# A change to a kernel

A Trainium2 kernel in raw Bass. Each change is traced through the code before it is run; then its result is given, and at the end why.

## The inputs

From the reference program:

~~~python
D_MODEL = 1024
BATCH = 1
SEQ = 512
DEPTH = 2
DEC_BATCH = 8
DEC_SEQ = 1
PAST_LEN = 2048
PAGE_SIZE = 128
N_MIXERS = 2
N_GMLP = (DEPTH + 1) // 2
N_ATT = DEPTH // 2
CHUNK = 128
GMLP_WIDTH = 2 * D_MODEL
GMLP_GROUPS = 8
GMLP_GROUP_DIM = GMLP_WIDTH // GMLP_GROUPS
N_HEADS = 16
HEAD_DIM = D_MODEL // N_HEADS
N_KV_HEADS = 4
GROUP = N_HEADS // N_KV_HEADS
IDX_HEADS = 8
IDX_DIM = 64
TOPK_MAX = 256
Q_BLOCK = 128
ROPE_THETA = 10000.0
IDX_SCALE = (IDX_DIM ** -0.5) * (IDX_HEADS ** -0.5)
ATT_SIZES = (N_HEADS * HEAD_DIM, N_KV_HEADS * HEAD_DIM, N_KV_HEADS * HEAD_DIM,
             IDX_HEADS * IDX_DIM, IDX_DIM, IDX_HEADS)
ATT_PROJ = sum(ATT_SIZES)
PEER_HEADS = 8
N_KEYS = 128
N_EXPERTS = N_KEYS * N_KEYS
PEER_TOPK = 16
PEER_KEY_DIM = 256
PEER_HALF = PEER_KEY_DIM // 2
PEER_BLOCK = 128
EPS = 1e-6
kernel_name = "gmlp_dsa_peer_hybrid_step"
~~~

The reference program's inputs, by name, type and shape:

~~~text
x_prompt: float32 [1, 512, 1024]
x_sample: float32 [8, 1, 1024]
cache_k: float32 [1, 160, 128, 4, 64]
cache_v: float32 [1, 160, 128, 4, 64]
cache_idx_k: float32 [1, 160, 128, 64]
page_table: int32 [8, 16]
norm_mix_g: float32 [2, 1024]
norm_ffn_g: float32 [2, 1024]
gmlp_w_in: float32 [1, 1024, 4096]
gmlp_v_g: float32 [1, 2048]
gmlp_w_s: float32 [1, 8, 128, 128]
gmlp_b_s: float32 [1, 8, 128]
gmlp_w_out: float32 [1, 2048, 1024]
att_w_in: float32 [1, 1024, 2120]
att_q_norm_g: float32 [1, 64]
att_k_norm_g: float32 [1, 64]
att_idx_k_norm_g: float32 [1, 64]
att_w_out: float32 [1, 1024, 1024]
peer_w_q: float32 [2, 1024, 2048]
peer_sub_k1: float32 [2, 128, 128]
peer_sub_k2: float32 [2, 128, 128]
peer_u: float32 [2, 16384, 1024]
peer_v: float32 [2, 16384, 1024]
~~~

## The kernel

This version passes the check below. Parts that the changes do not touch are left out, as marked.

~~~python
import math
from contextlib import ExitStack
import numpy as np
import concourse.bass as bass
from concourse import mybir
F32 = mybir.dt.float32
F32R = mybir.dt.float32r
BF16 = mybir.dt.bfloat16
U32 = mybir.dt.uint32
I32 = mybir.dt.int32
ALU = mybir.AluOpType
ACT = mybir.ActivationFunctionType
AX = mybir.AxisListType.X
P = 128
D = 1024
KC = D // P
TP, TS = 512, 8
T = TP + TS
HT = T // 2
# ... lines 20 to 25 left out
NHEAD, NKV, HD, IH = 16, 4, 64, 8
# ... lines 27 to 34 left out
LOW = -3.0e38
PHASES = [("v_in", VT), ("u_in", VT), ("w_out", VT), ("q0", HTN), ("s0", NK), ("y0", NK),
          ("att", 20), ("ao", 8), ("q1", HTN), ("s1", NK), ("y1", NK)]
BASE = {}
# ... lines 39 to 51 left out
        self.at = 0
    def up(self, by=1):
        self.at = self.at + by
        return by
# ... lines 56 to 60 left out
PAST, PAGES, NPOOL = 2048, 16, 160
SK = PAST + 1
UNIT = 4
NU = PAGES // UNIT
# ... lines 65 to 70 stand in the diff
    stop_slab = N_SLABS if layers == 2 else BASE["att"]
    es = ExitStack()
    with es:
        def sem(name):
            return es.enter_context(nc.semaphore(name))
        START = 16512
        def at(name, shape, dt, offset):
            assert offset + int(np.prod(shape[1:])) * mybir.dt.size(dt) <= 212800, (name, offset)
            return nc.alloc_sbuf_tensor_at(name, shape, dt, offset=START + offset)
        place = [0]
        def sb(name, shape, dt=F32):
# ... lines 82 to 85 left out
        h_at = place[0]
# ... lines 87 to 92 left out
        ident = sb("ident", [P, P])
# ... lines 94 to 99 left out
        rstd = sb("rstd", [P, T])
        top = place[0]
        def region(start=None):
            p = [top if start is None else start]
            def take(name, shape, dt=F32):
                t = at(name, shape, dt, p[0])
                p[0] += (int(np.prod(shape[1:])) * mybir.dt.size(dt) + 31) // 32 * 32
                take.end = p[0]
                return t
            take.end = p[0]
            return take
        take = region()
# ... lines 112 to 131 left out
        take = region()
# ... lines 133 to 147 left out
        row = take("row", [P, 2, PH, TOPK], U32)
# ... lines 149 to 154 left out
        HG = TG // 2
# ... lines 156 to 160 left out
        take = region()
# ... lines 162 to 165 left out
        end_y = take.end
        take = region()
        kiT = take("kiT", [P, T])
# ... lines 169 to 175 stand in the diff
        qA = take("qA", [P, 8, T])
        wi_tok = take("wi_tok", [P, 4, IH])
        mx = take("mx", [P, 64])
        nmx = take("nmx", [P, 64])
# ... lines 180 to 186 stand in the diff
        sinT = take("sinT", [P, T])
        rot = take("rot", [P, P])
# ... lines 189 to 195 stand in the diff
        after_tiles = take.end
        again_take = region(t_at)
        prob = [again_take(f"prob{r}", [P, 512]) for r in range(2)]
# ... lines 199 to 205 stand in the diff
        again = take("again", [P, 3])
# ... lines 207 to 226 stand in the diff
        gate_d = [nc.dram_tensor(f"gate_d{l}", [NG, P, NK, TG], F32).ap() for l in range(2)]
        raw_loaded = [sem(f"raw_loaded{r}") for r in range(4)]
        hi_done, lo_done, slab_done = sem("hi_done"), sem("lo_done"), sem("slab_done")
# ... lines 230 to 242 left out
        dve_step, act_step = sem("dve_step"), sem("act_step")
# ... lines 244 to 259 left out
        prep_done, prep_taken = sem("prep_done"), sem("prep_taken")
# ... lines 261 to 274 stand in the diff
        kv_out = sem("kv_out")
# ... lines 276 to 282 stand in the diff
                sp.dma_start(raw[r][:], a["slabs"][n].rearrange("p (c m) -> p c m", c=KC)).then_inc(
                    raw_loaded[r], 16)
            sp.dma_start(x[:], a["xT"]).then_inc(loaded, 16)
            for r in range(4):
                load(r, r)
            def next_load(q, r):
                sp.wait_ge(hi_done, q * 4 + (r - 3))
                sp.wait_ge(lo_done, q * 4 + (r - 3))
# ... lines 291 to 295 left out
            def peer_loads(l, last):
# ... lines 297 to 312 left out
                for b in range(4):
                    steps(12)
                    q1 = done[0] // 4
                    with sp.Fori(q1, q1 + P // HG // 4, 1) as q:
                        for r in range(4):
                            step(q, r)
                            if r % 2:
                                half = q * 4 + (b * P // HG - 4 * q1 + r + H0)
# ... lines 321 to 323 left out
                store_gates(NG - 1, 0, 2 * (H0 + TP // HG) + 4)
                steps(NK - done[0])
                loads(BASE[f"s{l}"] + NK + 4, last)
            def page(b, u, j):
                return sp.value_load(table[0:1, bass.ds(b * PAGES + u * UNIT + j, 1)], min_val=0, max_val=NPOOL - 1)
            loads(4, BASE["s0"] + 4)
            peer_loads(0, min(stop_slab, BASE["ao"] + 4))
# ... lines 331 to 354 stand in the diff
        @block.tensor
        def _(pe):
            def slab(n, r, par, m_hi, m_lo, start=True, stop=True, free=None):
# ... lines 358 to 361 left out
                for c in range(KC):
# ... lines 363 to 433 left out
            def peer(l):
# ... lines 435 to 484 left out
                base = BASE[f"y{l}"]
# ... lines 486 to 497 left out
            def attention():
                base = BASE["att"]
# ... lines 500 to 529 left out
                for b in range(4):
                    pe.transpose(misc[:, 2, b * IH:(b + 1) * IH], wiT[0:IH, b * P:(b + 1) * P], ident[0:IH, 0:IH])
                pe.matmul(misc[0:HD, 3, 0:TS], sel8[:], wiT[0:IH, TP:T], start=True, stop=True).then_inc(prep_done, 1)
                for j in range(2):
                    for b, (t0, w) in enumerate(BLOCK):
                        bank = misc[0:w, j, b * P:(b + 1) * P] if b < 4 else acc[0:w, 0, 0, j * P:(j + 1) * P]
# ... lines 536 to 588 stand in the diff
                    if i >= 2:
                        pe.wait_ge(log_taken, i - 1)
                    pe.matmul(acc[:, 0, i % 2, 0:(b + 1) * P], qA[p0:p0 + HD, h // 2, b * P:(b + 1) * P],
                              kT2[p0:p0 + HD, h // 4, 0:(b + 1) * P], start=True, stop=True).then_inc(log_done, 1)
                def turn(i):
                    b, h = divmod(i, NHEAD)
# ... lines 595 to 603 left out
                def pv(i):
# ... lines 605 to 608 left out
                    for k in range(b + 1):
                        last = pe.matmul(misc[:, i % 2, 0:HD], probT[i % 2][:, k, :],
                                         v_tok[:, k, (h // 4) * HD:(h // 4 + 1) * HD], start=k == 0, stop=k == b)
                    last.then_inc(pv_done, 1)
                for b in range(4):
                    for h in range(NHEAD + 2):
                        i = b * NHEAD + h
                        if h < NHEAD:
                            log_of(i)
                        if 1 <= h <= NHEAD:
# ... lines 619 to 624 stand in the diff
                        last = pe.transpose(acc[:, 1, k // 4, (k % 4) * P:(k % 4 + 1) * P], o_tok[:, k * P:(k + 1) * P],
# ... lines 626 to 665 stand in the diff
            peer(0)
# ... lines 667 to 674 left out
        def _(act):
# ... lines 676 to 760 left out
            def peer(l):
# ... lines 762 to 785 left out
                for b, (t0, w) in enumerate(BLOCK):
# ... lines 787 to 802 left out
                    if b < 4:
                        C0 = b * P // TG
                        q1 = done[0] // 4
                        with act.Fori(q1, q1 + P // HG // 4, 1) as q:
                            for r in range(4):
# ... lines 808 to 811 left out
                                half = q * 4 + (C0 * 2 - 4 * q1 + r + H0)
# ... lines 813 to 854 left out
            def attention():
                base = BASE["att"]
# ... lines 857 to 875 left out
                act.dma_start(outs["kiT"], kiT[0:HD]).then_inc(kv_out, 16)
                act.wait_ge(prep_done, 2)
                act.activation(v_tok[:, 0:4, :].rearrange("p b (j f) -> p j b f", j=2),
# ... lines 879 to 901 stand in the diff
                    act.wait_ge(nmx_done, i + 1)
                    act.activation(prob[i % 2][:, 0:n], prob[i % 2][:, 0:n], ACT.Exp, bias=nmx[:, i:i + 1],
                                   scale=HD ** -0.5, accum_out=psums[:, i:i + 1]).then_inc(exp_done, 1)
                def take_turned(i):
                    b = i // NHEAD
# ... lines 907 to 909 left out
                    act.activation(probT[i % 2][:, 0:b + 1, :], acc[:, 1, i % 2, 0:(b + 1) * P].rearrange(
                        "p (k t) -> p k t", t=P), ACT.Copy).then_inc(pT_done, 1)
                for b in range(4):
                    for h in range(NHEAD + 1):
                        i = b * NHEAD + h
                        if h < NHEAD:
# ... lines 916 to 918 left out
                    for k in range(2):
# ... lines 920 to 940 stand in the diff
                act.wait_ge(act_step, step.at)
                act.activation(h_hi[:, :, TP:T], oS[:], ACT.Copy).then_inc(oS_done, 1)
                plain("ao")
            peer(0)
# ... lines 945 to 951 stand in the diff
# ... lines 952 to 956 left out
        def _(dve):
# ... lines 958 to 1178 left out
            def attention():
                base = BASE["att"]
# ... lines 1181 to 1216 left out
                for s in range(20):
# ... lines 1218 to 1220 left out
                    src = acc[:, par, :, 0:HT]
# ... lines 1222 to 1233 left out
                    if kind not in ROPED:
                        dve.tensor_copy(halves(dest[kind](j)), src).then_inc(acc_free_dve, 1)
# ... lines 1236 to 1238 left out
                dve.wait_ge(rope_done, 20)
# ... lines 1240 to 1248 stand in the diff
                                    qA[odd * HD:(odd + 1) * HD, h // 2, TP:T]).then_inc(dve_step, step.up())
                for p in range(2):
                    for kk in range(2):
                        dve.tensor_copy(knew[kk * HD:(kk + 1) * HD, p, :],
                                        kT2[kk * HD:(kk + 1) * HD, 2 * p + kk, TP:T]).then_inc(dve_step, step.up())
                dve.wait_ge(dve_step, step.at)
                dve.sem_inc(qM_ready, 1)
# ... lines 1256 to 1265 stand in the diff
                    dve.wait_ge(relu_done, i + 1)
                    if h:
                        dve.wait_ge(idx_added, i)
                        dve.scalar_tensor_tensor(idxs[:, b, 0:n], relu[i % 2][:, 0:n], wi_tok[:, b, h:h + 1],
                                                 idxs[:, b, 0:n], ALU.mult, ALU.add).then_inc(idx_added, 1)
                    else:
                        dve.tensor_scalar(idxs[:, b, 0:n], relu[i % 2][:, 0:n], wi_tok[:, b, h:h + 1], None,
                                          ALU.mult).then_inc(idx_added, 1)
                dve.wait_ge(idx_added, 3 * IH)
# ... lines 1275 to 1278 left out
                for _ in range(KEEP_P // 8):
                    for b in range(1, 4):
                        dve.max(m8[:, b - 1, :], idxs[:, b, 0:(b + 1) * P]).then_inc(dve_step, step.up())
                    dve.wait_ge(dve_step, step.at)
                    for b in range(1, 4):
                        keys = idxs[:, b, 0:(b + 1) * P]
                        dve.match_replace(keys, m8[:, b - 1, :], keys, LOW).then_inc(dve_step, step.up())
                    dve.wait_ge(dve_step, step.at)
                for b in range(1, 4):
                    keys = idxs[:, b, 0:(b + 1) * P]
# ... lines 1289 to 1298 stand in the diff
                    dve.wait_ge(log_done, i + 1)
                    if i >= 2:
                        dve.wait_ge(ptr_done, i - 1)
                    dve.tensor_tensor_reduce(out=prob[i % 2][:, 0:n], in0=acc[:, 0, i % 2, 0:n], in1=idxs[:, b, 0:n],
                                             scale=1.0, scalar=LOW, op0=ALU.add, op1=ALU.max,
                                             accum_out=mx[:, i:i + 1]).then_inc(log_taken, 1)
                    dve.wait_ge(log_taken, i + 1)
                    dve.tensor_scalar(nmx[:, i:i + 1], mx[:, i:i + 1], -(HD ** -0.5), None, ALU.mult).then_inc(
# ... lines 1307 to 1315 left out
                for b in range(4):
# ... lines 1317 to 1324 left out
                    for k in range(2):
                        dve.wait_ge(oT_hi, 2 * b + k + 1)
                        part = h_hi[:, 4 * k:4 * k + 4, b * P:(b + 1) * P]
# ... lines 1328 to 1357 stand in the diff
                for m in range(8):
                    dve.wait_ge(slab_done, BASE["ao"] + m + 1)
                    dve.tensor_tensor(halves(x[:, m, :]), halves(x[:, m, :]), acc[:, m % 2, :, 0:HT], ALU.add).then_inc(
# ... lines 1361 to 1371 left out
        def _(pool):
# ... lines 1373 to 1389 left out
            def peer(l):
# ... lines 1391 to 1393 left out
                def gate_low(half, t0, par, first=False):
                    shape = [P, HG, P]
# ... lines 1396 to 1457 left out
def rotary():
    f = np.float32
    half = HD // 2
# ... lines 1461 to 1467 left out
def layout(i, layers=2):
# ... lines 1469 to 1481 left out
    keys = np.stack([np.asarray(i[n])[l].T for l in range(2) for n in ("peer_sub_k1", "peer_sub_k2")], 1)
    gains = np.stack([np.asarray(i[n])[l].reshape(KC, P).T for l in range(2) for n in ("norm_mix_g", "norm_ffn_g")], 1)
    s, t = np.arange(P)[:, None], np.arange(P)[None, :]
    arrays = {
# ... lines 1486 to 1492 left out
        "mbias": np.asarray(i["gmlp_b_s"])[0].reshape(-1),
        "wsT": ws.transpose(2, 0, 1),
        "wdiag": np.broadcast_to(ws[:, 0, 0][None, :, None], (TS, GROUPS, TS)),
        "wcaus": (s <= t).astype(f),
        "weye": np.eye(TS, dtype=f),
        "subk": keys,
    }
# ... lines 1500 to 1507 stand in the diff
            "again": g,
# ... lines 1509 to 1519 stand in the diff
    import concourse.bacc as bacc
# ... lines 1521 to 1523 left out
    a = {n: nc.dram_tensor(f"{n}_in", v.shape, mybir.dt.from_np(v.dtype), kind="ExternalInput").ap()
# ... lines 1525 to 1534 left out
~~~

## The check

Each version is built for the chip and then run in the instruction-level simulator with its race detector on. The run must end, and the outputs must be finite and agree with the reference within bounds. A version can fail by a data race, a semaphore race, a deadlock, NaN or inf, wrong values, a read of memory that it has not written, or a refusal by the build. The simulator fills memory that was never written with NaN and refuses most reads of bytes that still belong to an earlier tile.

## Change 1, to the kernel above

~~~diff
--- before.py
+++ after.py
@@ -65,6 +65,9 @@
 UK = UNIT * P
 IDX_SCALE = (HD ** -0.5) * (IH ** -0.5)
 KEEP_P, KEEP_S = 128, 256
+LANES = P // TS
+DIGITS = 32 // 4 + 3
+STEPS = NU * TS
 OUT = -1.0e30
 def build(nc, a, outs, layers=2):
     LAST_L = layers - 1
@@ -169,7 +172,6 @@
         wiT = take("wiT", [P, T])
         qi_at = take.end
         qiT = take("qiT", [P, 4, T])
-        score8 = at("score8", [TS, SK], F32, qi_at)
         kT2 = take("kT2", [P, NKV, T])
         vA = take("vA", [P, 2, T])
         v_tok = take("v_tok", [P, NB, 2 * P])
@@ -180,7 +182,7 @@
         psums = take("psums", [P, 64])
         rinv = take("rinv", [P, 64])
         m8 = take("m8", [P, 3, 8])
-        qiM = take("qiM", [HD, TS * (HD + 8)])
+        qiM = take("qiM", [P, TS * (HD + 8)])
         assert take.end >= sq_at + 4 * KC * T
         t_at = take.end
         cosT = take("cosT", [P, T])
@@ -189,7 +191,7 @@
         headones = take("headones", [P, P])
         traw = [take(f"traw{r}", [P, T]) for r in range(2)]
         sqh = [take(f"sqh{r}", [P, T]) for r in range(2)]
-        ra = take("ra", [P, T])
+        ra = rstd
         rb = take("rb", [P, T])
         ms_h = take("ms_h", [P, T])
         rms_h = take("rms_h", [P, T])
@@ -199,7 +201,7 @@
         probT = [again_take(f"probT{r}", [P, 4, P]) for r in range(2)]
         o_tok = again_take("o_tok", [P, D])
         pT_s = again_take("pT_s", [P, PAGES, P])
-        assert again_take.end <= after_tiles
+        take = region(max(after_tiles, again_take.end))
         relu = prob
         idxs = take("idxs", [P, 4, 512])
         cbias = take("cbias", [P, P])
@@ -207,20 +209,35 @@
         sel8 = take("sel8", [8, HD])
         e64 = take("e64", [HD, TS])
         e8 = take("e8", [P, TS])
-        e8T = take("e8T", [TS, P])
-        wiB = take("wiB", [HD, TS])
+        lanes = take("lanes", [P, 11], U32)
+        lane_step = take("lane_step", [P, 3])
+        lane_sum = take("lane_sum", [P, P])
+        digit = take("digit", [P, 1], U32)
+        bits = take("bits", [P, 1], U32)
+        trial = take("trial", [P, 1], U32)
+        flip = take("flip", [P, 1], U32)
+        limit = take("limit", [P, 1], U32)
+        hit = take("hit", [P, 1])
+        count = take("count", [P, 1])
+        need = take("need", [P, 1])
+        cutoff = take("cutoff", [P, 2])
         knew = take("knew", [P, 2, TS])
         pnew = take("pnew", [P, TS])
         pnewT = take("pnewT", [TS, P])
         oS = take("oS", [P, 8, TS])
         smx = take("smx", [P, 4])
         table = take("table", [1, TS * PAGES], I32)
-        unit = [take(f"unit{r}", [P, 2, UK]) for r in range(4)]
+        unit = [take(f"unit{r}", [P, UNIT, 2 * P + HD]) for r in range(4)]
         qM = take("qM", [P, 2, TS * (P + 16)])
-        logits_at = take.end
         logits = take("logits", [P, SK])
-        relu_s = at("relu_s", [HD, SK], F32, logits_at)
-        end_a = take.end
+        h_take = region(h_at)
+        relu_s = h_take("relu_s", [HD, SK])
+        score = h_take("score", [P, SK])
+        behind = h_take("behind", [P, SK])
+        wiB = h_take("wiB", [HD, TS, LANES])
+        passed = h_take("passed", [P, SK], BF16)
+        tied = at("tied", [P, SK], F32, h_at)
+        assert h_take.end <= h_at + 2 * 4 * KC * T
         acc = es.enter_context(nc.psum_tensor("acc", [P, 2, 2, 512], F32))
         misc = es.enter_context(nc.psum_tensor("misc", [P, 4, 512], F32))
         act_d = [nc.dram_tensor(f"act_d{l}", [NK, P, T], F32).ap() for l in range(2)]
@@ -261,14 +278,14 @@
         idx_done, relu_done, idx_added = sem("idx_done"), sem("relu_done"), sem("idx_added")
         unit_loaded = [sem(f"unit_loaded{r}") for r in range(4)]
         unit_used = sem("unit_used")
-        s_idx_done, s_relu_done = sem("s_idx_done"), sem("s_relu_done")
+        s_new_done, s_relu_done = sem("s_new_done"), sem("s_relu_done")
         s_score_done, s_score_taken = sem("s_score_done"), sem("s_score_taken")
-        s_log_done, s_log_taken = sem("s_log_done"), sem("s_log_taken")
+        s_log_taken = sem("s_log_taken")
         log_done, log_taken, nmx_done = sem("log_done"), sem("log_taken"), sem("nmx_done")
         exp_done, ptr_done, pT_done, pv_done = sem("exp_done"), sem("ptr_done"), sem("pT_done"), sem("pv_done")
         o_done, oT_done, oT_hi, oT_lo = sem("o_done"), sem("oT_done"), sem("oT_hi"), sem("oT_lo")
-        mask_ready, bias_done, bias_taken = sem("mask_ready"), sem("bias_done"), sem("bias_taken")
-        s_top = sem("s_top")
+        hit_ready, behind_loaded = sem("hit_ready"), sem("behind_loaded")
+        digit_done = sem("digit_done")
         s_max_done, s_exp_done, s_prob_done = sem("s_max_done"), sem("s_exp_done"), sem("s_prob_done")
         s_ptr_done, s_pT_done = sem("s_ptr_done"), sem("s_pT_done")
         s_pv_done, oS_done = sem("s_pv_done"), sem("oS_done")
@@ -276,7 +293,7 @@
         vout = sem("vout")
         block = es.enter_context(nc.Block())
         N_CONST = 11
-        N_ATT = 11
+        N_ATT = 13
         @block.sync
         def _(sp):
             def load(n, r):
@@ -331,24 +348,16 @@
             if layers == 2:
                 sp.wait_ge(att_loaded, 16 * N_ATT)
                 with sp.Fori(0, NU, 1) as u:
-                    for b in range(TS):
-                        r = b % 4
+                    for b in range(0, TS, 2):
                         sp.wait_ge(unit_used, u * TS + (b + 1))
                         for j in range(UNIT):
-                            sp.dma_start(unit[r][0:HD, 0, j * P:(j + 1) * P],
-                                         a["cikT"][bass.ds(page(b, u, j), 1)].squeeze(0)).then_inc(unit_loaded[r], 16)
-                with sp.Fori(0, NU, 1) as u:
-                    for b in range(TS):
-                        r = b % 4
-                        sp.wait_ge(unit_used, u * TS + (NU * TS + b + 1))
-                        for j in range(UNIT):
-                            sp.dma_start(unit[r][:, :, j * P:(j + 1) * P],
-                                         a["ckT"][bass.ds(page(b, u, j), 1)].squeeze(0)).then_inc(unit_loaded[r], 16)
+                            sp.dma_start(unit[b % 4][:, j, :], a["ck"][bass.ds(page(b, u, j), 1)].squeeze(0)).then_inc(
+                                unit_loaded[b % 4], 16)
                 with sp.Fori(0, TS, 1) as b:
                     for u in range(NU):
-                        sp.wait_ge(unit_used, b * NU + (2 * NU * TS + u + 1))
+                        sp.wait_ge(unit_used, b * NU + (STEPS + u + 1))
                         for j in range(UNIT):
-                            sp.dma_start(unit[u][:].rearrange("p a (b f) -> p (a b) f", f=2 * P)[:, j, :],
+                            sp.dma_start(unit[u][:, j, 0:2 * P],
                                          a["cv"][bass.ds(page(b, u, j), 1)].squeeze(0)).then_inc(unit_loaded[u], 16)
                 loads(BASE["ao"] + 4, BASE["s1"] + 4)
                 peer_loads(1, N_SLABS)
@@ -536,53 +545,83 @@
                         last = pe.transpose(bank, vA[:, j, t0:t0 + w], ident[:])
                 last.then_inc(prep_done, 1)
                 pe.wait_ge(prep_taken, 2)
-                for i in range(3 * IH):
+                def index_of(i):
                     b, h = 1 + i // IH, i % IH
                     p0 = (h % 2) * HD
                     if i >= 2:
                         pe.wait_ge(relu_done, i - 1)
-                    pe.matmul(misc[:, 2 + i % 2, 0:(b + 1) * P], qiT[p0:p0 + HD, h // 2, b * P:(b + 1) * P],
+                    pe.matmul(acc[:, 0, i % 2, 0:(b + 1) * P], qiT[p0:p0 + HD, h // 2, b * P:(b + 1) * P],
                               kiT[p0:p0 + HD, 0:(b + 1) * P], start=True, stop=True).then_inc(idx_done, 1)
-                pe.wait_ge(relu_done, 3 * IH)
                 pe.wait_ge(qM_ready, 1)
-                for u in range(NU):
-                    if u >= 2:
+                for k in range(STEPS):
+                    u, b = divmod(k, TS)
+                    r = b % 4
+                    if k < IH:
+                        for i in range(3):
+                            index_of(3 * k + i)
+                    if b == 0 and u >= 2:
                         pe.wait_ge(s_relu_done, u - 1)
-                    for b in range(TS):
-                        r = b % 4
-                        pe.wait_ge(unit_loaded[r], 16 * UNIT * (2 * u + b // 4 + 1))
-                        last = pe.matmul(misc[0:HD, 2 + u % 2, :], qiM[:, b * HD:(b + 1) * HD], unit[r][0:HD, 0, :],
-                                         start=b == 0, stop=b == TS - 1)
-                        last.then_inc(unit_used, 1)
+                        pe.wait_ge(s_log_taken, u - 1)
+                    pe.wait_ge(unit_loaded[r], 16 * UNIT * (2 * u + b // 4 + 1))
+                    for half in range(2):
+                        rows = slice(half * HD, (half + 1) * HD)
+                        pe.matmul(acc[0:HD, 1, u % 2, :].rearrange("p (j x) -> p j x", j=UNIT)[:, :, rows],
+                                  qiM[rows, b * HD:(b + 1) * HD], unit[r][rows, :, 2 * P:2 * P + HD],
+                                  start=b == 0, stop=b == TS - 1)
+                    for p in range(2):
+                        last = pe.matmul(misc[:, 2 + u % 2, :].rearrange("p (j x) -> p j x", j=UNIT),
+                                         qM[:, p, b * P:(b + 1) * P], unit[r][:, :, p * P:(p + 1) * P],
+                                         start=b == 0 and p == 0, stop=b == TS - 1 and p == 1)
+                    last.then_inc(unit_used, 1)
                 pe.wait_ge(s_relu_done, NU - 1)
+                pe.wait_ge(s_log_taken, NU - 1)
                 for b in range(TS):
-                    last = pe.matmul(misc[0:HD, 2, 0:1], qiM[:, b * HD:(b + 1) * HD], kiT[0:HD, TP + b:TP + b + 1],
-                                     start=b == 0, stop=b == TS - 1)
-                last.then_inc(s_idx_done, 1)
+                    pe.matmul(acc[0:HD, 1, 0, 0:1], qiM[0:HD, b * HD:(b + 1) * HD], kiT[0:HD, TP + b:TP + b + 1],
+                              start=b == 0, stop=b == TS - 1)
+                    for p in range(2):
+                        last = pe.matmul(misc[:, 2, 0:1], qM[:, p, b * P:(b + 1) * P], knew[:, p, b:b + 1],
+                                         start=b == 0 and p == 0, stop=b == TS - 1 and p == 1)
+                last.then_inc(s_new_done, 1)
                 for u in range(NU + 1):
                     n = UK if u < NU else 1
                     pe.wait_ge(s_relu_done, NU + 1)
                     if u >= 2:
                         pe.wait_ge(s_score_taken, u - 1)
-                    pe.matmul(misc[0:TS, 2 + u % 2, 0:n], wiB[:], relu_s[:, u * UK:u * UK + n], start=True,
-                              stop=True).then_inc(s_score_done, 1)
+                    pe.matmul(misc[:, u % 2, 0:n], wiB[:].rearrange("p b j -> p (b j)"),
+                              relu_s[:, u * UK:u * UK + n], start=True, stop=True).then_inc(s_score_done, 1)
                 pe.wait_ge(s_score_taken, NU + 1)
-                for u in range(NU):
-                    if u >= 2:
-                        pe.wait_ge(s_log_taken, u - 1)
-                    for b in range(TS):
-                        r = b % 4
-                        pe.wait_ge(unit_loaded[r], 16 * UNIT * (2 * (NU + u) + b // 4 + 1))
+                for k in range(DIGITS):
+                    pe.wait_ge(hit_ready, k + 1)
+                    pe.matmul(misc[:, 0, 0:1], lane_sum[:], hit[:], start=True, stop=True).then_inc(digit_done, 1)
+                pe.wait_ge(relu_done, 3 * IH)
+                pe.wait_ge(s_prob_done, 2)
+                for k in range(NU):
+                    if k >= 2:
+                        pe.wait_ge(s_pT_done, k - 1)
+                    for j in range(UNIT):
+                        g = k * UNIT + j
+                        last = pe.transpose(misc[:, 2 + k % 2, j * P:(j + 1) * P], logits[:, g * P:(g + 1) * P], ident[:])
+                    last.then_inc(s_ptr_done, 1)
+                pe.wait_ge(s_pT_done, NU - 1)
+                pe.transpose(misc[0:TS, 2, 0:P], pnew[:], ident[:]).then_inc(s_ptr_done, 1)
+                def s_values(k):
+                    b, u = divmod(k, NU)
+                    if k == 0:
+                        pe.wait_ge(s_pT_done, NU + 1)
+                    pe.wait_ge(unit_loaded[u], 16 * UNIT * (2 * NU + b + 1))
+                    for j in range(UNIT):
                         for p in range(2):
-                            last = pe.matmul(misc[:, 2 + u % 2, :], qM[:, p, b * P:(b + 1) * P], unit[r][:, p, :],
-                                             start=b == 0 and p == 0, stop=b == TS - 1 and p == 1)
-                        last.then_inc(unit_used, 1)
-                pe.wait_ge(s_log_taken, NU - 1)
-                for b in range(TS):
-                    for p in range(2):
-                        last = pe.matmul(misc[:, 2, 0:1], qM[:, p, b * P:(b + 1) * P], knew[:, p, b:b + 1],
-                                         start=b == 0 and p == 0, stop=b == TS - 1 and p == 1)
-                last.then_inc(s_log_done, 1)
+                            c0 = b * 16 + p * 8
+                            last = pe.matmul(misc[:, 2 + p, b * 8:b * 8 + 8], unit[u][:, j, p * P:(p + 1) * P],
+                                             pT_s[:, u * UNIT + j, c0:c0 + 8], start=u == 0 and j == 0, stop=False)
+                    last.then_inc(unit_used, 1)
+                    if u == NU - 1:
+                        for p in range(2):
+                            c0 = b * 16 + p * 8
+                            last = pe.matmul(misc[:, 2 + p, b * 8:b * 8 + 8], v_tok[0:TS, 4, p * P:(p + 1) * P],
+                                             pnewT[:, c0:c0 + 8], start=False, stop=True)
+                        if b == TS - 1:
+                            last.then_inc(s_pv_done, 1)
                 def log_of(i):
                     b, h = divmod(i, NHEAD)
                     p0 = (h % 2) * HD
@@ -619,6 +658,8 @@
                             turn(i - 1)
                         if h >= 2:
                             pv(i - 2)
+                        if h % 2 and h < NHEAD:
+                            s_values(i // 2)
                     pe.wait_ge(o_done, NHEAD * (b + 1))
                     pe.wait_ge(pT_done, NHEAD * (b + 1))
                     for k in range(8):
@@ -626,40 +667,6 @@
                                             ident[:])
                         if k % 4 == 3:
                             last.then_inc(oT_done, 1)
-                pe.wait_ge(mask_ready, 1)
-                for u in range(NU + 1):
-                    n = UK if u < NU else 1
-                    if u >= 2:
-                        pe.wait_ge(bias_taken, u - 1)
-                    pe.matmul(misc[:, 2 + u % 2, 0:n], e8T[:], score8[:, u * UK:u * UK + n], start=True,
-                              stop=True).then_inc(bias_done, 1)
-                pe.wait_ge(s_prob_done, 2)
-                for k in range(NU):
-                    if k >= 2:
-                        pe.wait_ge(s_pT_done, k - 1)
-                    for j in range(UNIT):
-                        g = k * UNIT + j
-                        last = pe.transpose(misc[:, 2 + k % 2, j * P:(j + 1) * P], logits[:, g * P:(g + 1) * P], ident[:])
-                    last.then_inc(s_ptr_done, 1)
-                pe.wait_ge(s_pT_done, NU - 1)
-                pe.transpose(misc[0:TS, 2, 0:P], pnew[:], ident[:]).then_inc(s_ptr_done, 1)
-                pe.wait_ge(s_pT_done, NU + 1)
-                pe.wait_ge(oT_lo, 8)
-                for b in range(TS):
-                    for u in range(NU):
-                        pe.wait_ge(unit_loaded[u], 16 * UNIT * (4 * NU + b + 1))
-                        vals = unit[u][:].rearrange("p a (b f) -> p (a b) f", f=2 * P)
-                        for j in range(UNIT):
-                            for p in range(2):
-                                c0 = b * 16 + p * 8
-                                last = pe.matmul(misc[:, p, b * 8:b * 8 + 8], vals[:, j, p * P:(p + 1) * P],
-                                                 pT_s[:, u * UNIT + j, c0:c0 + 8], start=u == 0 and j == 0, stop=False)
-                        last.then_inc(unit_used, 1)
-                    for p in range(2):
-                        c0 = b * 16 + p * 8
-                        last = pe.matmul(misc[:, p, b * 8:b * 8 + 8], v_tok[0:TS, 4, p * P:(p + 1) * P],
-                                         pnewT[:, c0:c0 + 8], start=False, stop=True)
-                last.then_inc(s_pv_done, 1)
                 pe.wait_ge(oS_done, 2)
             norm(1)
             linear("q0")
@@ -879,23 +886,53 @@
                                misc[:, 0:2, :].rearrange("p j (b f) -> p j b f", b=4), ACT.Copy).then_inc(act_step,
                                                                                                           step.up())
                 act.activation(v_tok[0:TS, 4, :], acc[0:TS, 0, 0, 0:2 * P], ACT.Copy).then_inc(prep_taken, 1)
-                for i in range(3 * IH):
-                    n = (2 + i // IH) * P
-                    act.wait_ge(idx_done, i + 1)
-                    if i >= 2:
-                        act.wait_ge(idx_added, i - 1)
-                    act.activation(relu[i % 2][:, 0:n], misc[:, 2 + i % 2, 0:n], ACT.Relu).then_inc(relu_done, 1)
+                def page(b, u, j):
+                    return act.value_load(table[0:1, b * PAGES + u * UNIT + j:b * PAGES + u * UNIT + j + 1], min_val=0,
+                                          max_val=NPOOL - 1)
+                def load_unit(k):
+                    u, b = divmod(k, TS)
+                    act.wait_ge(unit_used, k + 1)
+                    for j in range(UNIT):
+                        act.dma_start(unit[b % 4][:, j, :], a["ck"][bass.ds(page(b, u, j), 1)].squeeze(0)).then_inc(
+                            unit_loaded[b % 4], 16)
+                def take_products(u, n):
+                    act.activation(relu_s[:, u * UK:u * UK + n], acc[0:HD, 1, u % 2, 0:n], ACT.Relu).then_inc(
+                        s_relu_done, 1)
+                    act.activation(logits[:, u * UK:u * UK + n], misc[:, 2 + (u % 2), 0:n], ACT.Copy).then_inc(
+                        s_log_taken, 1)
+                act.wait_ge(slab_done, base + 20)
+                act.dma_start(behind[:], a["behind"].partition_broadcast(P)).then_inc(behind_loaded, 16)
+                load_unit(1)
+                load_unit(3)
+                for k in range(STEPS):
+                    if k < IH:
+                        for i in range(3 * k, 3 * k + 3):
+                            n = (2 + i // IH) * P
+                            act.wait_ge(idx_done, i + 1)
+                            if i >= 2:
+                                act.wait_ge(idx_added, i - 1)
+                            act.activation(relu[i % 2][:, 0:n], acc[:, 0, i % 2, 0:n], ACT.Relu).then_inc(relu_done, 1)
+                    if k % TS == TS - 1:
+                        act.wait_ge(unit_used, 4 + k + 1)
+                        take_products(k // TS, UK)
+                    if k % 2 and k + 4 < STEPS:
+                        load_unit(k + 4)
+                act.wait_ge(s_new_done, 1)
+                take_products(NU, 1)
                 for u in range(NU + 1):
                     n = UK if u < NU else 1
-                    act.wait_ge(unit_used, 4 + TS * (u + 1)) if u < NU else act.wait_ge(s_idx_done, 1)
-                    act.activation(relu_s[:, u * UK:u * UK + n], misc[0:HD, 2 + (u % 2), 0:n], ACT.Relu).then_inc(
-                        s_relu_done, 1)
-                act.wait_ge(s_score_done, NU + 1)
-                for u in range(NU + 1):
-                    n = UK if u < NU else 1
-                    act.wait_ge(unit_used, 4 + TS * (NU + u + 1)) if u < NU else act.wait_ge(s_log_done, 1)
-                    act.activation(logits[:, u * UK:u * UK + n], misc[:, 2 + (u % 2), 0:n], ACT.Copy).then_inc(
-                        s_log_taken, 1)
+                    act.wait_ge(s_score_done, u + 1)
+                    act.activation(score[:, u * UK:u * UK + n], misc[:, u % 2, 0:n], ACT.Copy).then_inc(s_score_taken, 1)
+                act.wait_ge(s_max_done, 1)
+                act.activation(logits[:], logits[:], ACT.Exp, bias=smx[:, 1:2], scale=HD ** -0.5,
+                               accum_out=smx[:, 2:3]).then_inc(s_exp_done, 1)
+                for k in range(NU + 1):
+                    act.wait_ge(s_ptr_done, k + 1)
+                    if k < NU:
+                        act.activation(pT_s[:, 4 * k:4 * k + 4, :], misc[:, 2 + k % 2, :].rearrange(
+                            "p (k t) -> p k t", t=P), ACT.Copy).then_inc(s_pT_done, 1)
+                    else:
+                        act.activation(pnewT[:], misc[0:TS, 2, 0:P], ACT.Copy).then_inc(s_pT_done, 1)
                 def exp_of(i):
                     b = i // NHEAD
                     n = (b + 1) * P
@@ -920,21 +957,11 @@
                         act.wait_ge(oT_done, 2 * b + k + 1)
                         act.activation(h_hi[:, 4 * k:4 * k + 4, b * P:(b + 1) * P],
                                        acc[:, 1, k, :].rearrange("p (k t) -> p k t", t=P), ACT.Copy).then_inc(oT_hi, 1)
-                act.wait_ge(s_max_done, 1)
-                act.activation(logits[:], logits[:], ACT.Exp, bias=smx[:, 1:2], scale=HD ** -0.5,
-                               accum_out=smx[:, 2:3]).then_inc(s_exp_done, 1)
-                for k in range(NU + 1):
-                    act.wait_ge(s_ptr_done, k + 1)
-                    if k < NU:
-                        act.activation(pT_s[:, 4 * k:4 * k + 4, :], misc[:, 2 + k % 2, :].rearrange(
-                            "p (k t) -> p k t", t=P), ACT.Copy).then_inc(s_pT_done, 1)
-                    else:
-                        act.activation(pnewT[:], misc[0:TS, 2, 0:P], ACT.Copy).then_inc(s_pT_done, 1)
                 act.wait_ge(s_pv_done, 1)
                 for p in range(2):
                     for kk in range(2):
                         for odd in range(2):
-                            src = misc[kk * HD:(kk + 1) * HD, p, 0:HD].rearrange("d (b j) -> d j b", j=8)
+                            src = misc[kk * HD:(kk + 1) * HD, 2 + p, 0:HD].rearrange("d (b j) -> d j b", j=8)
                             last = act.activation(oS[odd * HD:(odd + 1) * HD, 4 * p + 2 * kk:4 * p + 2 * kk + 2, :],
                                                   src[:, 4 * kk + odd:4 * kk + odd + 3:2, :], ACT.Copy)
                             last.then_inc(act_step, step.up())
@@ -945,7 +972,8 @@
             if layers == 2:
                 act.wait_ge(acc_free_dve, DVE_TILES["att"] + 2)
                 for dst, src in ((cosT, "cos"), (sinT, "sin"), (rot, "rot"), (headones, "headones"), (again, "again"),
-                                 (cbias, "cbias"), (sel8, "sel8"), (e64, "e64"), (e8, "e8"), (e8T, "e8T"),
+                                 (cbias, "cbias"), (sel8, "sel8"), (e64, "e64"), (e8, "e8"), (lanes, "lanes"),
+                                 (lane_step, "lane_step"), (lane_sum, "lane_sum"),
                                  (table, "table")):
                     act.dma_start(dst[:], a[src]).then_inc(att_loaded, 16)
                 norm(2, lambda c: (acc_free_dve, DVE_TILES["att"] - 8 + c + 3))
@@ -1240,9 +1268,11 @@
                 def diag(t, width):
                     return t.rearrange("p (b w) -> p b w", w=width)
                 qi_rows = diag(qiM[:], HD + 8)
-                for odd in range(2):
-                    dve.tensor_copy(qi_rows[:, :, odd:8:2], qiT[odd * HD:(odd + 1) * HD, :, TP:T].rearrange(
-                        "d i b -> d b i")).then_inc(dve_step, step.up())
+                for half in range(2):
+                    for odd in range(2):
+                        dve.tensor_copy(qi_rows[half * HD:(half + 1) * HD, :, odd:8:2],
+                                        qiT[odd * HD:(odd + 1) * HD, :, TP:T].rearrange("d i b -> d b i")).then_inc(
+                            dve_step, step.up())
                 for h in range(NHEAD):
                     p, kk, odd = h // 8, h // 4 % 2, h % 2
                     dve.tensor_copy(diag(qM[:, p, :], P + 16)[kk * HD:(kk + 1) * HD, :, h],
@@ -1256,10 +1286,54 @@
                 dve.wait_ge(prep_done, 1)
                 dve.tensor_scalar(wi_tok[:].rearrange("p b h -> p (b h)"), misc[:, 2, 0:4 * IH], IDX_SCALE, None,
                                   ALU.mult).then_inc(dve_step, step.up())
-                dve.scalar_tensor_tensor(wiB[:], misc[0:HD, 3, 0:TS], IDX_SCALE, e64[:], ALU.mult, ALU.mult).then_inc(
+                shape = [HD, TS, LANES]
+                dve.scalar_tensor_tensor(wiB[:], misc[0:HD, 3, 0:TS].unsqueeze(2).to_broadcast(shape), IDX_SCALE,
+                                         e64[:].unsqueeze(2).to_broadcast(shape), ALU.mult, ALU.mult).then_inc(
                     dve_step, step.up())
                 dve.wait_ge(dve_step, step.at)
                 dve.sem_inc(prep_taken, 1)
+                def ordered(op):
+                    op.then_inc(dve_step, step.up())
+                    dve.wait_ge(dve_step, step.at)
+                def trials(values, at_least, wanted, k):
+                    ordered(dve.tensor_scalar(passed[:], values, at_least, 0.0, ALU.is_ge, ALU.add,
+                                              accum_out=count[:]))
+                    dve.tensor_scalar(hit[:], count[:], wanted, None, ALU.is_ge).then_inc(hit_ready, 1)
+                    dve.wait_ge(digit_done, k + 1)
+                def search():
+                    dve.memset(bits[:], 0).then_inc(dve_step, step.up())
+                    dve.memset(cutoff[:, 1:2], 0.0).then_inc(dve_step, step.up())
+                    dve.wait_ge(dve_step, step.at)
+                    dve.wait_ge(s_score_taken, NU + 1)
+                    for k in range(8):
+                        ordered(dve.tensor_tensor(trial[:], bits[:], lanes[:, k:k + 1], ALU.bitwise_or))
+                        ordered(dve.tensor_tensor(limit[:], trial[:], lanes[:, 8:9] if k == 0 else flip[:],
+                                                  ALU.bitwise_xor))
+                        trials(score[:], limit[:].bitcast(F32), float(KEEP_S), k)
+                        ordered(dve.tensor_copy(digit[:], misc[:, 0, 0:1]))
+                        ordered(dve.tensor_scalar(digit[:], digit[:], 28 - 4 * k, None, ALU.logical_shift_left))
+                        ordered(dve.tensor_tensor(bits[:], bits[:], digit[:], ALU.bitwise_or))
+                        if k == 0:
+                            ordered(dve.tensor_scalar(flip[:].bitcast(I32), bits[:].bitcast(I32), 31, None,
+                                                      ALU.arith_shift_right))
+                            ordered(dve.tensor_tensor(flip[:], flip[:], lanes[:, 10:11], ALU.bitwise_xor))
+                            ordered(dve.tensor_tensor(flip[:], flip[:], lanes[:, 9:10], ALU.bitwise_or))
+                    ordered(dve.tensor_tensor(cutoff[:, 0:1].bitcast(U32), bits[:], flip[:], ALU.bitwise_xor))
+                    dve.wait_ge(behind_loaded, 16)
+                    dve.scalar_tensor_tensor(tied[:], score[:], cutoff[:, 0:1], behind[:], ALU.is_equal,
+                                             ALU.mult).then_inc(dve_step, step.up())
+                    dve.wait_ge(dve_step, step.at)
+                    ordered(dve.tensor_scalar(score[:], score[:], cutoff[:, 0:1], 0.0, ALU.is_gt, ALU.add,
+                                              accum_out=count[:]))
+                    ordered(dve.tensor_scalar(need[:], count[:], -1.0, float(KEEP_S), ALU.mult, ALU.add))
+                    for k in range(3):
+                        ordered(dve.tensor_tensor(limit[:].bitcast(F32), cutoff[:, 1:2], lane_step[:, k:k + 1],
+                                                  ALU.add))
+                        trials(tied[:], limit[:].bitcast(F32), need[:], 8 + k)
+                        ordered(dve.scalar_tensor_tensor(cutoff[:, 1:2], misc[:, 0, 0:1], float(LANES ** (2 - k)),
+                                                         cutoff[:, 1:2], ALU.mult, ALU.add))
+                    ordered(dve.scalar_tensor_tensor(score[:], tied[:], cutoff[:, 1:2], score[:], ALU.is_ge, ALU.add))
+                    ordered(dve.tensor_scalar(score[:], score[:], 0.0, OUT, ALU.is_equal, ALU.mult))
                 for i in range(3 * IH):
                     b, h = 1 + i // IH, i % IH
                     n = (b + 1) * P
@@ -1289,10 +1363,19 @@
                     dve.tensor_scalar(keys, keys, LOW, OUT, ALU.not_equal, ALU.mult).then_inc(dve_step, step.up())
                 dve.tensor_copy(idxs[:, 0, 0:P], cbias[:]).then_inc(dve_step, step.up())
                 dve.wait_ge(dve_step, step.at)
-                for u in range(NU + 1):
-                    n = UK if u < NU else 1
-                    dve.wait_ge(s_score_done, u + 1)
-                    dve.tensor_copy(score8[:, u * UK:u * UK + n], misc[0:TS, 2 + u % 2, 0:n]).then_inc(s_score_taken, 1)
+                search()
+                dve.wait_ge(s_log_taken, NU + 1)
+                dve.tensor_tensor_reduce(out=logits[:], in0=logits[:], in1=score[:], scale=1.0, scalar=LOW,
+                                         op0=ALU.add, op1=ALU.max, accum_out=smx[:, 0:1]).then_inc(
+                    dve_step, step.up())
+                dve.wait_ge(dve_step, step.at)
+                dve.tensor_scalar(smx[:, 1:2], smx[:, 0:1], -(HD ** -0.5), None, ALU.mult).then_inc(s_max_done, 1)
+                dve.wait_ge(s_exp_done, 1)
+                dve.reciprocal(smx[:, 3:4], smx[:, 2:3]).then_inc(dve_step, step.up())
+                dve.wait_ge(dve_step, step.at)
+                dve.tensor_scalar(logits[:], logits[:], smx[:, 3:4], None, ALU.mult).then_inc(s_prob_done, 1)
+                dve.wait_ge(s_prob_done, 1)
+                dve.tensor_scalar(pnew[:], e8[:], logits[:, PAST:SK], None, ALU.mult).then_inc(s_prob_done, 1)
                 def biased(i):
                     b = i // NHEAD
                     n = (b + 1) * P
@@ -1328,30 +1411,6 @@
                         dve.tensor_tensor(h_lo[:, 4 * k:4 * k + 4, b * P:(b + 1) * P],
                                           acc[:, 1, k, :].rearrange("p (k t) -> p k t", t=P), part.bitcast(F32),
                                           ALU.subtract).then_inc(oT_lo, 1)
-                dve.wait_ge(s_score_taken, NU + 1)
-                for k in range(KEEP_S // 8):
-                    dve.max(m8[0:TS, 0, :], score8[:]).then_inc(s_top, 1)
-                    dve.wait_ge(s_top, k * 2 + 1)
-                    dve.match_replace(score8[:], m8[0:TS, 0, :], score8[:], LOW).then_inc(s_top, 1)
-                    dve.wait_ge(s_top, k * 2 + 2)
-                dve.tensor_scalar(score8[:], score8[:], LOW, OUT, ALU.not_equal, ALU.mult).then_inc(mask_ready, 1)
-                for u in range(NU + 1):
-                    n = UK if u < NU else 1
-                    dve.wait_ge(bias_done, u + 1)
-                    part = logits[:, u * UK:u * UK + n]
-                    if u == 0:
-                        dve.wait_ge(s_log_taken, NU + 1)
-                    dve.tensor_tensor(part, part, misc[:, 2 + u % 2, 0:n], ALU.add).then_inc(bias_taken, 1)
-                dve.wait_ge(bias_taken, NU + 1)
-                dve.tensor_reduce(smx[:, 0:1], logits[:], AX, ALU.max).then_inc(dve_step, step.up())
-                dve.wait_ge(dve_step, step.at)
-                dve.tensor_scalar(smx[:, 1:2], smx[:, 0:1], -(HD ** -0.5), None, ALU.mult).then_inc(s_max_done, 1)
-                dve.wait_ge(s_exp_done, 1)
-                dve.reciprocal(smx[:, 3:4], smx[:, 2:3]).then_inc(dve_step, step.up())
-                dve.wait_ge(dve_step, step.at)
-                dve.tensor_scalar(logits[:], logits[:], smx[:, 3:4], None, ALU.mult).then_inc(s_prob_done, 1)
-                dve.wait_ge(s_prob_done, 1)
-                dve.tensor_scalar(pnew[:], e8[:], logits[:, PAST:SK], None, ALU.mult).then_inc(s_prob_done, 1)
                 dve.wait_ge(oS_done, 1)
                 dve.tensor_tensor(h_lo[:, :, TP:T], oS[:], h_hi[:, :, TP:T].bitcast(F32), ALU.subtract).then_inc(
                     oS_done, 1)
@@ -1500,8 +1559,14 @@
     if layers == 2:
         cos, sin, swap = rotary()
         g = np.stack([np.tile(np.asarray(i[n])[0], 2) for n in ("att_q_norm_g", "att_k_norm_g", "att_idx_k_norm_g")], 1)
-        ck = np.asarray(i["cache_k"])[0]
-        own = np.arange(P)[:, None] // 16 == np.arange(TS)[None, :]
+        ck, cik = np.asarray(i["cache_k"])[0], np.asarray(i["cache_idx_k"])[0]
+        own = np.arange(P)[:, None] // LANES == np.arange(TS)[None, :]
+        lane, lane_sample = np.arange(P) % LANES, np.arange(P) // LANES
+        u32 = np.uint32
+        top, every = u32(1 << 31), u32(0xFFFFFFFF)
+        lanes = np.concatenate([lane[:, None].astype(u32) << (28 - 4 * np.arange(8, dtype=u32))[None, :],
+                                np.where(lane < LANES // 2, every, top)[:, None],
+                                np.full((P, 1), top), np.full((P, 1), every)], 1).astype(u32)
         arrays |= {
             "cos": cos, "sin": sin, "rot": swap,
             "headones": np.kron(np.eye(2, dtype=f), np.ones((HD, HD), f)),
@@ -1509,11 +1574,13 @@
             "cbias": np.where(t <= s, f(0), f(OUT)).astype(f),
             "sel8": np.tile(np.eye(IH, dtype=f), (1, TS)),
             "e64": np.kron(np.eye(TS, dtype=f), np.ones((IH, 1), f)),
-            "e8": own.astype(f), "e8T": own.T.astype(f),
+            "e8": own.astype(f), "lanes": lanes, "behind": np.arange(SK, 0, -1).astype(f),
+            "lane_step": (lane[:, None] * LANES ** np.arange(2, -1, -1)).astype(f),
+            "lane_sum": (own[:, lane_sample] & (lane > 0)[:, None]).astype(f),
             "table": np.asarray(i["page_table"]).reshape(1, -1),
-            "ckT": ck.reshape(NPOOL, P, 2, P).transpose(0, 3, 2, 1),
+            "ck": np.concatenate([ck.reshape(NPOOL, P, 2, P).transpose(0, 3, 2, 1).reshape(NPOOL, P, 2 * P),
+                                  cik.reshape(NPOOL, 2, HD, HD).transpose(0, 1, 3, 2).reshape(NPOOL, P, HD)], 2),
             "cv": np.asarray(i["cache_v"])[0].reshape(NPOOL, P, NKV * HD),
-            "cikT": np.asarray(i["cache_idx_k"])[0].transpose(0, 2, 1),
         }
     return {k: np.ascontiguousarray(v) for k, v in arrays.items()}
 def kernel(**inputs):
~~~

### Trace

1. Hunks in order.
- Constants `LANES`=16, `DIGITS`=11, `STEPS`=32.
- SBUF: `score8` goes, `qiM` spans 128 partitions, `ra` becomes `rstd`, and the `take` region restarts past both overlays. Search scalars are added, `unit` becomes [P,4,320], and `relu_s`, `score`, `behind`, `wiB`, `passed`, `tied` move over `h_at`.
- Semaphores: `s_new_done`, `hit_ready`, `behind_loaded`, `digit_done` come in; `s_idx_done`, `s_log_done`, `mask_ready`, `bias_*`, `s_top` go. `N_ATT`=13.
- SP loads only even b of the joined cache `ck`; ACT loads odd b.
- PE: index and logit products merge into one loop over `acc[:,1]` and `misc` banks 2,3; `index_of` moves to `acc[:,0]`; digit matmuls are added; values interleave with prompt attention in `misc` 2,3.
- ACT: merged taking of products, and softmax moved forward.
- DVE: `qiM` filled on both halves, broadcast `wiB`, radix search instead of `max`/`match_replace`.
- Host: `ck` holds 256 key columns plus 64 index columns; lane tables are added.

2. Space over `h_at`. `relu_s`, `score`, `behind` take 8196 padded to 8224 each, so 24672. `wiB` takes 8*16*4=512, and `passed` takes 4098 padded to 4128. The sum is 29312, against 2*4*8*520=33280. The assert holds. The total end of SBUF depends on sizes left out, so it cannot be formed.

3. Are the h bytes dead when overwritten? ACT issues `behind` after `slab_done` reaches `base + 20`. DVE writes `wiB` after `prep_done` 1, which follows the projections on PE. The first `h_hi` write of attention comes after the ACT exp, which waits `s_max_done`, and that follows DVE's last read of `score`. `tied` covers `relu_s`, but DVE first waits `s_score_taken` NU+1=5, so the five score matmuls are done. These overlays are ordered.

4. Unit slots. Four `unit_used` credits precede the loop, as ACT's `4 + k + 1` implies; the lines that give them are left out. Load k waits `unit_used` >= k+1, so load 5 needs 6, which is step 1 finished, the previous user of slot 1. Load 31 is issued at k=27 with wait 32, step 27. SP has slots 0,2 and ACT 1,3. Each slot receives eight loads of four pages: 64*8=512=16*UNIT*2*NU. The value phase then waits 64*(8+b+1). For b=0,u=1, SP waits 34, meaning step 29, the last user of slot 1. The counts meet, and no slot has two unfinished rounds.

5. Can ACT and PE block each other? At k=1 ACT takes relu 3..5, then `load_unit(5)` waits for step 1, which needs only `index_of` 3..5 and load 1 (issued before the loop). At k=7 ACT waits 12 and takes unit 0. PE at k=16 waits `s_relu_done` 1 and `s_log_taken` 1, both given at k=7. At k=31 ACT waits 36, step 31. DVE's index loop only needs `relu_done`. No cycle appears.

6. Constants: cos, sin, rot, headones, again, cbias, sel8, e64, e8, lanes, lane_step, lane_sum, table make 13, as `N_ATT`. Whether ACT itself waits `att_loaded` before reading `table` lies in lines left out.

7. The new index products. For each step PE runs
`for half in range(2)` with output `acc[0:HD, 1, u % 2, :]...[:, :, rows]` and `start=b == 0`.
Bank (1,u%2) has 512 fp32 columns. Half 0 writes columns 0..63 of each 128, half 1 columns 64..127, both on partitions 0..63, thus quadrants 0 and 1. Do two starts in one bank harm each other? The Trainium skill's PSUM page says a matmul with `first_mm` clears the written-bits of the whole 2 KiB bank on the quadrants written, not just its own columns, and that a second open group's start makes the first group's next matmul overwrite.
- b=0, half 0, start: writes its 256 columns, bits set.
- b=0, half 1, start: clears all 512 columns' bits, then sets only its own 256.
- b=1, half 0, no start: bits clear, so it overwrites; half 1 accumulates.
- b=2..7: both halves accumulate.
The b=0 product for half 0 is lost.

8. Does losing it matter? `qiM` is diagonal: `qi_rows = diag(qiM[:], HD + 8)` puts sample b's heads at columns b*64+b*8 .. +8. So b=0's matmul gives output rows 0..7 and zeros elsewhere, while b=1 gives zeros in rows 0..7. After the overwrite, rows 0..7 are 0.0 for half 0. `take_products` applies Relu, giving `relu_s` zero for sample 0 on the first 64 tokens of all 16 pages: 1024 of 2048 cached keys. Their `score` is 0. No later line restores them.

9. Could the host layout make the order harmless? `cik.reshape(NPOOL, 2, HD, HD).transpose(0, 1, 3, 2)` puts tokens 0..63 in partitions 0..63 and tokens 64..127 in 64..127, dims along the partition. Half 0 is real data, so the loss stands. The logit group beside it uses `start=b == 0 and p == 0` over the same columns, one start per bank, and is right.

10. A second doubt at the same lines: half 0 contracts partitions 0..63 and half 1 partitions 64..127, so these are different row tiles writing one bank and quadrant with nothing between them. The skill reports a collision on the chip for that. Whether a same-queue pair is reported by the detector is not shown, so it stays a possible race report.

11. Values: `start=u == 0 and j == 0` for columns b*8..b*8+8 in `misc[:, 2 + p]`. The start for b=1 comes after b=0's group closed with `stop=True`; data stay, only bits clear. Steps i//2 run 0..31. `pv` uses `misc` 0,1 and `turn` uses `acc[:,1]`, so banks do not cross.

12. Search: `hit_ready` k+1 and `digit_done` k+1 alternate. `misc[:,0,0:1]` is read and waited for by `ordered` before the next hit. Lane 0 is excluded from `lane_sum`, so the sum is the largest passing digit. Ties use `behind` from 2049 down, with three digits reaching 4095. Sound, given right scores. Every value in it is finite even with the zeros from step 8.

13. Weighing. Synchronisation and overlays close. The loss in steps 7 and 8 follows from the skill's rule on `first_mm`. Sample 0 then ranks half its cache with score 0, its 256 kept keys change, and its decode output should leave the bound with finite numbers. The row-tile conflict is the next most likely report, if the detector models it.

Verdict before the run: it gives wrong values (chance of passing: 8 in 100).

### Result

The version failed with a data race.

~~~text
PsumBankConflict: PSUM bank conflict (core 0): PE WRITE(acc) and the earlier PE WRITE(acc) both use PSUM bank 2, partitions 0-31, and nothing orders them: the earlier instruction is PE instruction #18262 and engine PE is only synchronized with PE instructions through #18259. PSUM collision: two Tensor Engine matmuls from different row tiles (stationary operands at SBUF partitions 0 and 64, tiling mode 64x64) write the same PSUM bank quadrant (partitions 0-63 and 0-63) without ordering. The PE array runs different row tiles of one tiling mode concurrently; on trn2 this is NRT error 1004 (PSUM_COLLISION) at 4 or more fp32 columns per matmul and silently wrong sums at 1-2 columns.
Prior Instruction I-9303 :  PE Matmult wait:S[unit_loaded0]>=64 out=[dt.float32@acc_set+1024:[[2048, 64], [128, 4], [1, 64]]] in=[dt.float32@unit0_181_set+256:[[1280, 64], [320, 4], [1, 64]], dt.float32@qiM_139_set:[[576, 64], [1, 64]]] start_tensor_calc=True stop_tensor_calc=False tile_size=(64, 64) tile_position=(0, 0) 
Current Instruction I-9304 :  PE Matmult out=[dt.float32@acc_set+1088:[[2048, 64], [128, 4], [1, 64]]] in=[dt.float32@unit0_181_set+82176:[[1280, 64], [320, 4], [1, 64]], dt.float32@qiM_139_set+36864:[[576, 64], [1, 64]]] start_tensor_calc=True stop_tensor_calc=False tile_size=(64, 64) tile_position=(64, 0) 
~~~

## Why change 1 failed

Another version passed the same check. Against the failing version (the hunks that bear on the fault; one other is left out):

~~~diff
--- before.py
+++ after.py
@@ -560,12 +560,13 @@
                         for i in range(3):
                             index_of(3 * k + i)
                     if b == 0 and u >= 2:
-                        pe.wait_ge(s_relu_done, u - 1)
+                        pe.wait_ge(s_relu_done, 2 * (u - 1))
                         pe.wait_ge(s_log_taken, u - 1)
                     pe.wait_ge(unit_loaded[r], 16 * UNIT * (2 * u + b // 4 + 1))
                     for half in range(2):
                         rows = slice(half * HD, (half + 1) * HD)
-                        pe.matmul(acc[0:HD, 1, u % 2, :].rearrange("p (j x) -> p j x", j=UNIT)[:, :, rows],
+                        pe.matmul((acc[0:HD, 1, u % 2, 0:UK // 2] if half == 0 else misc[0:HD, u % 2, 0:UK // 2]
+                                   ).rearrange("p (j x) -> p j x", j=UNIT),
                                   qiM[rows, b * HD:(b + 1) * HD], unit[r][rows, :, 2 * P:2 * P + HD],
                                   start=b == 0, stop=b == TS - 1)
                     for p in range(2):
@@ -573,7 +574,7 @@
                                          qM[:, p, b * P:(b + 1) * P], unit[r][:, :, p * P:(p + 1) * P],
                                          start=b == 0 and p == 0, stop=b == TS - 1 and p == 1)
                     last.then_inc(unit_used, 1)
-                pe.wait_ge(s_relu_done, NU - 1)
+                pe.wait_ge(s_relu_done, 2 * (NU - 1))
                 pe.wait_ge(s_log_taken, NU - 1)
                 for b in range(TS):
                     pe.matmul(acc[0:HD, 1, 0, 0:1], qiM[0:HD, b * HD:(b + 1) * HD], kiT[0:HD, TP + b:TP + b + 1],
@@ -584,7 +585,7 @@
                 last.then_inc(s_new_done, 1)
                 for u in range(NU + 1):
                     n = UK if u < NU else 1
-                    pe.wait_ge(s_relu_done, NU + 1)
+                    pe.wait_ge(s_relu_done, 2 * NU + 1)
                     if u >= 2:
                         pe.wait_ge(s_score_taken, u - 1)
                     pe.matmul(misc[:, u % 2, 0:n], wiB[:].rearrange("p b j -> p (b j)"),
@@ -896,8 +897,14 @@
                         act.dma_start(unit[b % 4][:, j, :], a["ck"][bass.ds(page(b, u, j), 1)].squeeze(0)).then_inc(
                             unit_loaded[b % 4], 16)
                 def take_products(u, n):
-                    act.activation(relu_s[:, u * UK:u * UK + n], acc[0:HD, 1, u % 2, 0:n], ACT.Relu).then_inc(
-                        s_relu_done, 1)
+                    if u < NU:
+                        keys = relu_s[:, u * UK:u * UK + n].rearrange("p (j h x) -> p j h x", j=UNIT, h=2)
+                        act.activation(keys[:, :, 0], acc[0:HD, 1, u % 2, 0:UK // 2].rearrange(
+                            "p (j x) -> p j x", j=UNIT), ACT.Relu).then_inc(s_relu_done, 1)
+                        act.activation(keys[:, :, 1], misc[0:HD, u % 2, 0:UK // 2].rearrange(
+                            "p (j x) -> p j x", j=UNIT), ACT.Relu).then_inc(s_relu_done, 1)
+                    else:
+                        act.activation(relu_s[:, PAST:SK], acc[0:HD, 1, 0, 0:n], ACT.Relu).then_inc(s_relu_done, 1)
                     act.activation(logits[:, u * UK:u * UK + n], misc[:, 2 + (u % 2), 0:n], ACT.Copy).then_inc(
                         s_log_taken, 1)
                 act.wait_ge(slab_done, base + 20)
~~~

In the merged loop both halves write one PSUM bank: `for half in range(2)` sends each product to `acc[0:HD, 1, u % 2, :]`. At u=0 that is element 1024 of `acc`, bank 2 in the message. Half 0 has its stationary operand `qiM[rows, ...]` at partitions 0..63, and half 1 at 64..127. They are thus row tiles (0, 0) and (64, 0), I-9303 and I-9304, issued back to back with no wait between them. Their columns are disjoint, but both cover partitions 0..63.

The deciding rule stands in the message and in the Trainium skill's PSUM page: row tiles of one tiling mode run concurrently and must not write one bank and quadrant unordered. Queue order on PE does not supply that order.

The repair cures it. Half 1 goes to `misc[0:HD, u % 2, 0:UK // 2]`, another bank. ACT then takes two products per unit, so the waits become `2 * (u - 1)`, `2 * (NU - 1)` and `2 * NU + 1`. The score matmuls that reuse `misc` banks 0 and 1 wait for the last count, 9.

A chip would be harmed: each matmul writes 256 fp32 columns, and the page reports error 1004 at 4 or more.

The earlier kernel used one 64-row matmul per sample, `unit[r][0:HD, 0, :]`, and so had one row tile.

The trace in hindsight. Step 10 named the exact pair and the chip's collision, then left it as "a possible race report", and step 13 ranked it below wrong values. Its sentence "Synchronisation and overlays close" is false for the same reason: this pair has no order. It assumed that a pair on one queue might not count as unordered. The PSUM page names two TensorE writes from different row tiles as a collision, and the printed loop has no wait between the halves at the first step. That made it certain, and met before any output is compared.

Steps 7 and 8 hold by the skill's rule on `first_mm`: the second `start=b == 0` clears the bank's bits, and 1024 keys of sample 0 lose their product. This is not run, since the race stopped the check first. The passing version lacks this fault, because each half has its own bank.

Step 12 is false in "Every value in it is finite". For lane 0 at k=0 the trial is 0, and XOR with `every` gives 0xFFFFFFFF, a NaN in `limit`. `lane > 0` in `lane_sum` keeps that lane out of the digit. Whether the check would object is not run.

To carry over. When a contraction is split into partition halves 0..63 and 64..127, check that the two matmuls write different PSUM banks or quadrants, or are ordered by a wait or an explicit drain; disjoint columns and a shared PE queue do not protect them.
